# A change to a kernel

A Trainium2 kernel in raw Bass for eight cores. Each change is traced through the code before it is run; then its result is given, and at the end why.

## The reference

~~~python
import jax, jax.numpy as jnp
from jax import lax
import numpy as np
D_MODEL = 2048
BATCH = 4
SEQ = 8192
DEPTH = 1
DEC_BATCH = 1
DEC_SEQ = 16384
PAST_LEN = 128
GRID_W = 64
NA_KH = 8
NA_KW = 16
H_A = 16
DH_A = 64
D_A = H_A * DH_A
H_B = 16
DH_B = 64
D_B = H_B * DH_B
CHUNK = 128
D_MIX = D_A + D_B
D_IN_MIX = 3 * D_A + 2 * D_B
D_FF = 5632
EPS = 1e-6
kernel_name = "hymba_natten_gmlp_macaron_encoder"
def rmsnorm(x, g):
    x32 = x.astype(jnp.float32)
    y = x32 * lax.rsqrt(jnp.mean(x32 * x32, axis=-1, keepdims=True) + EPS)
    return (y * g.astype(jnp.float32)).astype(x.dtype)
def swiglu(h, w_in, w_out):
    gate, up = jnp.split(h @ w_in, 2, axis=-1)
    return (jax.nn.silu(gate) * up) @ w_out
def neighbourhood_attention(q, k, v, rpb):
    b, t, h, dh = q.shape
    rows = t // GRID_W
    kh = min(NA_KH, rows)
    qg = q.reshape(b, rows, GRID_W, h, dh)
    kg = k.reshape(b, rows, GRID_W, h, dh)
    vg = v.reshape(b, rows, GRID_W, h, dh)
    r = jnp.arange(rows)
    row_start = jnp.clip(r - kh // 2, 0, rows - kh)
    key_rows = row_start[:, None] + jnp.arange(kh)[None, :]
    k_blk = jnp.take(kg, key_rows, axis=1)
    v_blk = jnp.take(vg, key_rows, axis=1)
    c = jnp.arange(GRID_W)
    col_start = jnp.clip(c - NA_KW // 2, 0, GRID_W - NA_KW)
    col_off = c[None, :] - c[:, None]
    col_valid = (c[None, :] >= col_start[:, None]) & (c[None, :] < col_start[:, None] + NA_KW)
    row_off = key_rows - r[:, None]
    ri = (row_off + NA_KH - 1)[:, None, :, None]
    ci = (jnp.clip(col_off, -(NA_KW - 1), NA_KW - 1) + NA_KW - 1)[None, :, None, :]
    bias = rpb[:, ri, ci].astype(jnp.float32)
    bias = jnp.where(col_valid[None, :, None, :], bias, -jnp.inf)
    scale = dh ** -0.5
    s = jnp.einsum('brqhd,brkwhd->bhrqkw', qg, k_blk).astype(jnp.float32) * scale + bias
    p = jax.nn.softmax(s.reshape(b, h, rows, GRID_W, kh * GRID_W), axis=-1)
    p = p.reshape(b, h, rows, GRID_W, kh, GRID_W).astype(v.dtype)
    o = jnp.einsum('bhrqkw,brkwhd->brqhd', p, v_blk)
    return o.reshape(b, t, h * dh)
def spatial_gating(u, g, gate_norm, w_s, b_s):
    b, t, _ = u.shape
    g = rmsnorm(g, gate_norm)
    gc = g.reshape(b, t // CHUNK, CHUNK, H_B, DH_B)
    mixed = jnp.einsum('hpq,bcqhd->bcphd', w_s, gc) + b_s.T[None, None, :, :, None]
    return u * mixed.reshape(b, t, D_B)
def encoder_layer(x, ffn1_norm, ffn1_w_in, ffn1_w_out, mix_norm, w_in_mix, q_norm, k_norm,
                  attn_rpb, gate_norm, w_spatial, b_spatial, out_norm_a, out_norm_b, w_out_mix,
                  ffn2_norm, ffn2_w_in, ffn2_w_out, final_norm):
    b, t, _ = x.shape
    x = x + 0.5 * swiglu(rmsnorm(x, ffn1_norm), ffn1_w_in, ffn1_w_out)
    h = rmsnorm(x, mix_norm)
    z = h @ w_in_mix
    q, k, v, u, g = jnp.split(z, [D_A, 2 * D_A, 3 * D_A, 3 * D_A + D_B], axis=-1)
    q = rmsnorm(q.reshape(b, t, H_A, DH_A), q_norm)
    k = rmsnorm(k.reshape(b, t, H_A, DH_A), k_norm)
    v = v.reshape(b, t, H_A, DH_A)
    a = neighbourhood_attention(q, k, v, attn_rpb)
    sg = spatial_gating(jax.nn.gelu(u, approximate=False), jax.nn.gelu(g, approximate=False),
                        gate_norm, w_spatial, b_spatial)
    o = jnp.concatenate([rmsnorm(a, out_norm_a), rmsnorm(sg, out_norm_b)], axis=-1) @ w_out_mix
    x = x + o
    x = x + 0.5 * swiglu(rmsnorm(x, ffn2_norm), ffn2_w_in, ffn2_w_out)
    return rmsnorm(x, final_norm)
def setup_inputs(seed: int = 0) -> dict:
    key = jax.random.key(seed)
    ks = jax.random.split(key, 22)
    f32 = jnp.float32
    def nrm(k, shape, scale):
        return jax.random.normal(k, shape, f32) * scale
    def gain(k, shape):
        return 1.0 + 0.05 * jax.random.normal(k, shape, f32)
    return {
        "x_prompt": nrm(ks[0], (BATCH, SEQ, D_MODEL), 1.0),
        "x_sample": nrm(ks[1], (DEC_BATCH, DEC_SEQ, D_MODEL), 1.0),
        "ffn1_norm": gain(ks[2], (DEPTH, D_MODEL)),
        "ffn1_w_in": nrm(ks[3], (DEPTH, D_MODEL, 2 * D_FF), D_MODEL ** -0.5),
        "ffn1_w_out": nrm(ks[4], (DEPTH, D_FF, D_MODEL), D_FF ** -0.5),
        "mix_norm": gain(ks[5], (DEPTH, D_MODEL)),
        "w_in_mix": nrm(ks[6], (DEPTH, D_MODEL, D_IN_MIX), D_MODEL ** -0.5),
        "q_norm": gain(ks[7], (DEPTH, DH_A)),
        "k_norm": gain(ks[8], (DEPTH, DH_A)),
        "attn_rpb": nrm(ks[9], (DEPTH, H_A, 2 * NA_KH - 1, 2 * NA_KW - 1), 0.1),
        "gate_norm": gain(ks[10], (DEPTH, D_B)),
        "w_spatial": nrm(ks[11], (DEPTH, H_B, CHUNK, CHUNK), CHUNK ** -0.5),
        "b_spatial": gain(ks[12], (DEPTH, H_B, CHUNK)),
        "out_norm_a": gain(ks[13], (DEPTH, D_A)),
        "out_norm_b": gain(ks[14], (DEPTH, D_B)),
        "w_out_mix": nrm(ks[15], (DEPTH, D_MIX, D_MODEL), D_MIX ** -0.5),
        "ffn2_norm": gain(ks[16], (DEPTH, D_MODEL)),
        "ffn2_w_in": nrm(ks[17], (DEPTH, D_MODEL, 2 * D_FF), D_MODEL ** -0.5),
        "ffn2_w_out": nrm(ks[18], (DEPTH, D_FF, D_MODEL), D_FF ** -0.5),
        "final_norm": gain(ks[19], (DEPTH, D_MODEL)),
    }
def reference(x_prompt, x_sample, ffn1_norm, ffn1_w_in, ffn1_w_out, mix_norm, w_in_mix, q_norm,
              k_norm, attn_rpb, gate_norm, w_spatial, b_spatial, out_norm_a, out_norm_b, w_out_mix,
              ffn2_norm, ffn2_w_in, ffn2_w_out, final_norm):
    def run(x):
        for l in range(DEPTH):
            x = encoder_layer(x, ffn1_norm[l], ffn1_w_in[l], ffn1_w_out[l], mix_norm[l], w_in_mix[l],
                              q_norm[l], k_norm[l], attn_rpb[l], gate_norm[l], w_spatial[l],
                              b_spatial[l], out_norm_a[l], out_norm_b[l], w_out_mix[l],
                              ffn2_norm[l], ffn2_w_in[l], ffn2_w_out[l], final_norm[l])
        return x
    y_prompt = run(x_prompt)
    y_sample = run(x_sample)
    return (y_prompt, y_sample)
~~~

## The kernel

This version passes the check below. Parts that the changes do not touch are left out, as marked.

~~~python
import numpy as np
import concourse.bass as bass
import concourse.mybir as mybir
from concourse.bass_utils import run_bass_kernel_spmd
F32 = mybir.dt.float32
BF16 = mybir.dt.bfloat16
AF = mybir.ActivationFunctionType
ALU = mybir.AluOpType
D = 2048
C = 16
DFF = 5632
HC = 44
T = 512
HT = 448
NEG = -30000.0
EPS = 1e-6
# ... lines 17 to 24 left out
class Res:
    __slots__ = ("w", "r", "name")
    def __init__(self, name=""):
        self.w = None
        self.r = {}
        self.name = name
class Sched:
    NDMA = 24
# ... lines 33 to 51 left out
    def _new_sem(self, e):
        self.semgen[e] += 1
        self.sem[e] = self.nc.alloc_semaphore(f"s_{e}_{self.semgen[e]}")
# ... lines 55 to 78 left out
    def op(self, e, fn, reads=(), writes=()):
        self._deps(e, reads, writes)
        inst = fn(self.eng[e])
        if self.cnt[e] >= self.SEM_MAX:
            self._new_sem(e)
        self.cnt[e] += 1
        inst.then_inc(self.sem[e], 1)
        tok = Tok(e, self.sem[e], self.cnt[e], (e, self.semgen[e]))
        for r in reads:
            r.r[e] = tok
        for w in writes:
            w.w = tok
            w.r = {}
        self.last[e] = tok
        self.n_inst += 1
        return tok
    def dma(self, q, out, in_, reads=(), writes=(), after=None):
        self._deps(q, reads, writes)
        if after is not None:
            self._wait(q, after)
        lo, hi = (0, 8) if q == "sp" else (8, self.NDMA)
        i = self.dma_rr_q.get(q, lo)
        self.dma_rr_q[q] = lo + (i + 1 - lo) % (hi - lo)
        key = ("dma", i)
        if self.dma_cnt[i] > 0:
            self._wait(q, Tok("dma", self.dma_sems[i], self.dma_cnt[i] * 16, key))
        inst = self.eng[q].dma_start(out=out, in_=in_)
        self.dma_cnt[i] += 1
        inst.then_inc(self.dma_sems[i], 16)
        tok = Tok("dma", self.dma_sems[i], self.dma_cnt[i] * 16, key)
        for r in reads:
            r.r[key] = tok
        for w in writes:
            w.w = tok
            w.r = {}
        self.n_inst += 1
        return tok
    def all_tokens(self):
        toks = list(self.last.values())
        for i in range(self.NDMA):
            if self.dma_cnt[i] > 0:
                toks.append(Tok("dma", self.dma_sems[i], self.dma_cnt[i] * 16, ("dma", i)))
# ... lines 121 to 128 left out
    def finish(self):
        toks = self.all_tokens()
        for t in toks:
            if t.kind != "sp":
                self._wait("sp", t)
def build_program(NT, tops, bots):
    nc = bass.Bass("TRN2", target_bir_lowering=False)
    S = Sched(nc)
    NTOK_EXT = NT * T + 512
    def dram_in(name, shape, dt=F32):
        return nc.dram_tensor(name, list(shape), dt, kind="ExternalInput").ap()
    def dram_scr(name, shape, dt):
        return nc.dram_tensor(name, list(shape), dt, kind="Internal").ap()
    xin = dram_in("xin", [NT, 128, C * T])
    xh = dram_in("xh", [128, C * HT])
    w1i = dram_in("w1i", [HC, 128, 4096])
    w1o = dram_in("w1o", [16, 128, 5632])
    wfm = dram_in("wfm", [24, 128, 2048])
    wtm = dram_in("wtm", [4, 128, 8192])
    wmo = dram_in("wmo", [16, 128, 2048])
    w2i = dram_in("w2i", [HC, 128, 4096])
    w2o = dram_in("w2o", [16, 128, 5632])
# ... lines 151 to 157 stand in the diff
    y = nc.dram_tensor("y", [NT, 128, C * T], F32, kind="ExternalOutput").ap()
    win_s = [dram_scr(f"win_s{f}", [HC, 128, 4096], BF16) for f in range(2)]
    wout_s = [dram_scr(f"wout_s{f}", [16, 128, 5632], BF16) for f in range(2)]
    wfm_s = dram_scr("wfm_s", [24, 128, 2048], BF16)
    wtm_s = dram_scr("wtm_s", [4, 128, 8192], BF16)
    wmo_s = dram_scr("wmo_s", [16, 128, 2048], BF16)
    tbl_s = dram_scr("tbl_s", [16, 128, 1600], BF16)
    x1_s = dram_scr("x1_s", [NT, 128, C * T], F32)
    q_s = dram_scr("q_s", [NT, 128, 16, T], BF16)
    sg_s = dram_scr("sg_s", [NT, 128, 8 * T], BF16)
# ... lines 168 to 177 left out
    sg_res = [Res() for _ in range(NT)]
# ... lines 179 to 182 left out
    def view(ar, off, dt, shape):
        n = 1
        for s_ in shape:
            n *= s_
        if dt == F32:
            ap = ar[:, off // 4: off // 4 + n]
        else:
            ap = ar[:, off // 4: off // 4 + n // 2].bitcast(BF16)
        if len(shape) == 2:
            ap = ap.rearrange("p (a b) -> p a b", a=shape[0], b=shape[1])
        elif len(shape) == 3:
            ap = ap.rearrange("p (a b c) -> p a b c", a=shape[0], b=shape[1], c=shape[2])
        return ap
# ... lines 196 to 199 left out
    def ps_get(pool="all"):
        lst = PS_POOLS[pool]
        b = lst[ps_rr[pool] % len(lst)]
        ps_rr[pool] += 1
        return psum[b], ps_res[b]
# ... lines 205 to 208 left out
    HIDA = arena("hida", 45056)
    NG = 11
    WRA = arena("wra", NG * 4096)
    MISC = arena("misc", 37 * 1024)
    def allocator(ar, size):
        off = [0]
        def alloc(dt, shape):
            n = 1
            for s_ in shape:
                n *= s_
            nb = (n * (4 if dt == F32 else 2) + 31) // 32 * 32
            ap = view(ar, off[0], dt, shape)
            off[0] += nb
            assert off[0] <= size, off[0]
            return ap
        return alloc
    calloc = allocator(CONST, 18 * 1024)
    onesf = calloc(F32, [128])
# ... lines 227 to 233 stand in the diff
    epsb = calloc(F32, [1])
    const_res = Res("const")
    X = view(XA, 0, F32, [C, T])
    X_res = [Res(f"x{c}") for c in range(C)]
    Hb = [view(HA, 0, BF16, [C, T]), view(HB, 0, BF16, [C, T])]
    Hb_res = [[Res() for c in range(C)] for _ in range(2)]
# ... lines 240 to 246 stand in the diff
    gran_res = [Res(f"ring{i}") for i in range(NG)]
    gpos = [0]
    def ring_get(nbytes):
        n = (nbytes + 4095) // 4096
        if gpos[0] + n > NG:
# ... lines 252 to 256 left out
    def ring_load(src, dst, key, n):
        ap, rs = ring_get(2 * n)
        if first[0]:
            S.dma("pool", ap, src, writes=rs)
            S.dma("sp", dst, ap, reads=rs, writes=[wr(key)])
        else:
            S.dma("sp", ap, dst, reads=[wr(key)], writes=rs)
        return ap, rs
    malloc = allocator(MISC, 37 * 1024)
    SQ = [malloc(F32, [T]) for _ in range(2)]
    SQ_res = [Res() for _ in range(2)]
    ACC = malloc(F32, [T])
    ACC_res = Res()
    RSTD = malloc(F32, [T])
    RSTD_res = Res()
    STMP = [malloc(F32, [T]) for _ in range(2)]
    STMP_res = [Res() for _ in range(2)]
    SGN = malloc(BF16, [8, T])
# ... lines 275 to 294 stand in the diff
    PT = [valloc_b(BF16, [T]) for _ in range(4)]
    PT_res = [Res() for _ in range(4)]
    RSC = valloc_b(F32, [T])
    RSC_res = Res()
    RDEN = valloc_b(F32, [T])
    RDEN_res = Res()
    A32 = valloc_b(F32, [T])
    A32_res = Res()
    ACCA = valloc_b(F32, [T])
    ACCA_res = Res()
# ... lines 305 to 307 left out
    VP = [halloc(BF16, [8, 128]) for _ in range(3)]
# ... lines 309 to 317 left out
    Xc = [X[:, c, :] for c in range(C)]
    def load_x(i):
        for g in range(4):
# ... lines 321 to 323 left out
            else:
                S.dma("pool", X[:, 4 * g:4 * g + 4, 0:HT],
                      xh[:, g * 4 * HT:(g + 1) * 4 * HT].rearrange("p (a b) -> p a b", a=4, b=HT),
                      writes=X_res[4 * g:4 * g + 4])
    load_x(0)
    S.dma("sp", gv, gv_d, writes=[const_res])
    S.dma("sp", bsT.rearrange("p a b -> p (a b)"), bsT_d, writes=[const_res])
    S.op("dve", lambda e: e.memset(onesf, 1.0), writes=[const_res])
    S.op("dve", lambda e: e.memset(epsb, EPS), writes=[const_res])
    S.op("dve", lambda e: e.memset(blockones, 0.0), writes=[const_res])
    S.op("dve", lambda e: e.memset(blockones[0:64, 0:64], 1.0), writes=[const_res])
# ... lines 335 to 350 stand in the diff
    S.dma("sp", k_s[:, :, NT * T + HT:NTOK_EXT], SGN[:, :, 0:64], reads=[SGN_res], writes=[pad_res])
    S.dma("sp", v_s[NT * T + HT:NTOK_EXT, :], SGN[0:64, 0:4, :].rearrange("p a b -> p (a b)"), reads=[SGN_res],
          writes=[pad_res])
    for i in range(NT):
        for o in range(2):
            S.dma("sp", q_s[i][64 - 64 * o:128 - 64 * o, o::2, :], SGN[64 - 64 * o:128 - 64 * o], reads=[SGN_res],
# ... lines 357 to 359 left out
    deferred = []
# ... lines 361 to 363 left out
    for m in range(16):
        deferred.append((wmo_s[m], wmo[m], ("wmo", m)))
    for j in range(HC):
        deferred.append((win_s[1][j], w2i[j], ("win", 1, j)))
    for m in range(16):
        deferred.append((wout_s[1][m], w2o[m], ("wout", 1, m)))
    conv = {"k": 0}
    def conv_step(tok):
        if conv["k"] < len(deferred):
# ... lines 373 to 387 stand in the diff
        r, rr = rstd or (RSTD, RSTD_res)
        S.op("pe", lambda e: e.matmul(ps[:, 0:w], onesf, a[:, 0:w], start=True, stop=True),
             reads=[ar, const_res], writes=[pr])
        S.op("act", lambda e: e.activation(out=r[:, 0:w], in_=ps[:, 0:w], func=AF.Ln, bias=epsb[:, 0:1],
                                           scale=1.0 / Dn),
# ... lines 393 to 418 stand in the diff
            psu, pru = ps_get()
            for kc in range(16):
                S.op("pe", lambda e, kc=kc: e.matmul(psg[:, 0:W], sv[:, 0, kc, :], H[:, kc, 0:W],
                                                     start=(kc == 0), stop=(kc == 15)),
                     reads=sres + [H_res[kc]], writes=[prg])
            for kc in range(16):
                S.op("pe", lambda e, kc=kc: e.matmul(psu[:, 0:W], sv[:, 1, kc, :], H[:, kc, 0:W],
                                                     start=(kc == 0), stop=(kc == 15)),
                     reads=sres + [H_res[kc]], writes=[pru])
            st, sr = STMP[j % 2], STMP_res[j % 2]
            if rstd is None:
                S.op("act", lambda e: e.activation(out=st[:, 0:W], in_=psg[:, 0:W], func=AF.Silu), reads=[prg], writes=[sr])
            else:
                if j == 0:
                    rstd()
                S.op("dve", lambda e: e.tensor_tensor(out=st, in0=psg, in1=RSTD, op=ALU.mult),
                     reads=[prg, RSTD_res], writes=[sr])
                S.op("act", lambda e: e.activation(out=st, in_=st, func=AF.Silu), reads=[sr], writes=[sr])
                S.op("dve", lambda e: e.tensor_tensor(out=st, in0=st, in1=RSTD, op=ALU.mult),
                     reads=[sr, RSTD_res], writes=[sr])
            tok = S.op("dve", lambda e: e.tensor_tensor(out=HID[:, j, 0:W], in0=st[:, 0:W], in1=psu[:, 0:W], op=ALU.mult),
# ... lines 440 to 446 stand in the diff
            sv = slot.rearrange("p (j col) -> p j col", j=44, col=128)
            ps, pr = ps_get("all" if side is None else "m")
            for j in range(HC):
                S.op("pe", lambda e, j=j: e.matmul(ps[:, 0:W], sv[:, j, :], HID[:, j, 0:W], start=(j == 0),
                                                   stop=(j == HC - 1)),
                     reads=sres + [seg[j // 8]], writes=[pr])
                n += 1
                if side is not None and n % every == 0:
                    next(side, None)
# ... lines 456 to 461 stand in the diff
        W = HT if halo else T
        H, H_res = Hb[i % 2], Hb_res[i % 2]
# ... lines 464 to 494 stand in the diff
                continue
            slot, sres = ring_load(wfm[idx], wfm_s[idx], ("wfm", idx), 2048)
            sv = slot.rearrange("p (kc col) -> p kc col", kc=16, col=128)
            ps, pr = ps_get()
            for kc in range(16):
                S.op("pe", lambda e, kc=kc: e.matmul(ps[:, 0:W], sv[:, kc, :], H[:, kc, 0:W],
                                                     start=(kc == 0), stop=(kc == 15)),
                     reads=sres + [H_res[kc]], writes=[pr])
# ... lines 503 to 515 stand in the diff
            for o in range(2):
                S.dma("pool", q_s[i][64 * o:64 * o + 64, o::2, :], QN[64 * o:64 * o + 64], reads=[seg[1], qz_res[i]],
                      writes=[q_res[i]])
            t0 = 256 + i * T
            S.dma("pool", k_s[:, :, t0:t0 + T], KN, reads=[seg[2]], writes=[kv_res[2 * i + 1], kv_res[2 * i + 2]])
        else:
# ... lines 522 to 553 stand in the diff
            else:
# ... lines 555 to 624 stand in the diff
    BOT = [[(3, 0, 8)], [(2, 0, 8)], [(4, 1, 8), (7, 7, 8)], [(5, 3, 8), (6, 5, 8)], [(0, 0, 2), (1, 0, 4)]]
    cnt = {"s": 0}
    def head_loads(i, h):
        edge = i in tops or i in bots
        kv = kv_res[2 * i:2 * i + 4] + [pad_res]
        c = h // 2
        if h == 0 and edge:
            S.dma("pool", WM[i % 2], wmask_d[:, i * 64:(i + 1) * 64], writes=[WM_res[i % 2]])
        if h % 2 == 0:
            S.dma("pool", KP[c % 2], k_s[:, c, i * T:i * T + 2 * T], reads=kv, writes=[KP_res[c % 2]])
# ... lines 635 to 640 left out
    def attn(i):
# ... lines 642 to 646 left out
        for h in range(16):
# ... lines 648 to 650 left out
            vp, vr = VP[h % 3], VP_res[h % 3]
# ... lines 652 to 654 left out
            for bi, bank in enumerate(banks):
                if bi == 2 and h + 2 < 16:
                    head_loads(i, h + 2)
                pss, prs = ps_get("s")
                k = cnt["s"]
                cnt["s"] += 1
                s32, sr = S32[k % 2], S32_res[k % 2]
                pt, pr = PT[k % 4], PT_res[k % 4]
# ... lines 663 to 684 left out
                def pv(offs=offs, pt=pt, pr=pr, hs=hs, vp=vp, vr=vr, bi=bi, last=bi == len(banks) - 1, c=c, o=o, po=po, qo=qo):
# ... lines 686 to 692 left out
                    if last:
                        S.op("act", lambda e: e.activation(out=RSC[qo:qo + 64, :], in_=pso[qo:qo + 64, :], func=AF.Ln),
                             reads=[pro], writes=[RSC_res])
                        S.op("act", lambda e: e.activation(out=RDEN[po:po + 64, :], in_=RSC[qo:qo + 64, :], func=AF.Exp,
                                                           scale=-1.0), reads=[RSC_res], writes=[RDEN_res])
# ... lines 698 to 700 left out
                        if o == 1:
# ... lines 702 to 707 left out
                            else:
                                sq, sqr = SQ[c % 2], SQ_res[c % 2]
# ... lines 710 to 730 left out
    def stage_b(i):
        pss = {}
# ... lines 733 to 744 left out
        def wout_evac(m):
            psa, pra, psb, prb = pss.pop(m)
            st, sr = STMP[m % 2], STMP_res[m % 2]
# ... lines 748 to 756 left out
        if i > 0:
# ... lines 758 to 765 left out
            nxt = 6
        else:
            nxt = 0
# ... lines 769 to 774 left out
        ffn_in(1, H, H_res, T, False, rstd=lambda: norm_rstd(T, D))
        if i + 1 < NT:
            S.dma("pool", SGN.rearrange("p a b -> p (a b)"), sg_s[i + 1], reads=[sg_res[i + 1]], writes=[SGN_res])
            head_loads(i + 1, 0)
            head_loads(i + 1, 1)
            gen = attn(i + 1)
            ffn_out(1, T, gen)
            for _ in gen:
# ... lines 783 to 795 stand in the diff
    head_loads(0, 1)
    for _ in attn(0):
        pass
    for i in range(NT):
        stage_b(i)
    final_rstd()
    for m in range(16):
        final_apply(NT - 1, m)
    S.finish()
# ... lines 805 to 814 stand in the diff
    for kc in range(64):
        for c in range(64):
            cs = min(max(c - 8, 0), 48)
            if cs <= kc < cs + 16:
                col = rpb[:, :, kc - c + 15]
# ... lines 820 to 828 left out
    return np.concatenate([inner.reshape(16, 128, 576), full.reshape(16, 128, 1024)], axis=2)
def window_mask(grow0, NT, seq_of_row):
    m = np.zeros((2, NT, 8, 8), np.float32)
    for i in range(NT):
        for b in range(8):
            G = grow0 + 8 * i + b
            st, ln = seq_of_row(G)
            rs = min(max(G - 4, st), st + ln - 8)
            for j in range(8):
                for a in range(2):
                    Gk = grow0 + 8 * i + 2 * j + a - 4
                    if rs <= Gk < rs + 8:
                        m[a, i, j, b] = 1.0
    full = np.repeat(m[:, None], 64, axis=1).reshape(128, NT * 64)
    return np.ascontiguousarray(full)
def fm_tiles(xt):
# ... lines 845 to 851 stand in the diff
    if grow0 - 4 >= 0:
        halo[0:256] = x_all[t0 - 256:t0]
    if grow0 + 8 * NT + 3 <= nrows_total:
# ... lines 855 to 861 stand in the diff
def prep_weights(ffn1_norm, ffn1_w_in, ffn1_w_out, mix_norm, w_in_mix, q_norm, k_norm, attn_rpb, gate_norm,
                 w_spatial, b_spatial, out_norm_a, out_norm_b, w_out_mix, ffn2_norm, ffn2_w_in, ffn2_w_out, final_norm):
    f32 = np.float32
    def fm(v, n):
        return np.asarray(v, f32).reshape(n, 128).T
    def win(w):
        return np.ascontiguousarray(np.asarray(w, f32).reshape(16, 128, 2, HC, 128).transpose(3, 1, 2, 0, 4)).reshape(HC, 128, 4096)
    def cols(w, n):
        k = w.shape[0] // 128
        m = w.shape[1] // n
        return np.ascontiguousarray(np.asarray(w, f32).reshape(k, 128, m, n).transpose(2, 1, 0, 3)).reshape(m, 128, k * n)
    gv = np.concatenate([
        fm(ffn1_norm[0], 16), fm(mix_norm[0], 16), fm(ffn2_norm[0], 16), fm(final_norm[0], 16),
        fm(out_norm_a[0], 8), fm(out_norm_b[0], 8),
        np.tile(np.asarray(q_norm[0], f32), 2)[:, None], np.tile(np.asarray(k_norm[0], f32), 2)[:, None]], axis=1)
    ggb = np.broadcast_to(np.asarray(gate_norm[0], f32), (128, 1024))
    wsT = np.asarray(w_spatial[0], f32).transpose(2, 0, 1).reshape(128, 16 * 128)
    bs = np.asarray(b_spatial[0], f32)
    bsT = np.repeat(bs.reshape(8, 2, 128), 64, axis=1).transpose(1, 0, 2).reshape(128, 8 * 128)
    wm = w_in_mix[0]
    return dict(
        w1i=win(ffn1_w_in[0]), w1o=cols(ffn1_w_out[0], 128),
        wfm=cols(np.concatenate([wm[:, 0:2048], wm[:, 3072:4096]], axis=1), 128),
        wtm=cols(np.concatenate([wm[:, 2048:3072], wm[:, 4096:5120]], axis=1), 512),
        wmo=cols(w_out_mix[0], 128), w2i=win(ffn2_w_in[0]), w2o=cols(ffn2_w_out[0], 128),
        tbl=bias_table(np.asarray(attn_rpb[0], f32)),
        gv=np.ascontiguousarray(gv, f32), ggb=np.ascontiguousarray(ggb, f32), wsT=np.ascontiguousarray(wsT),
        bsT=np.ascontiguousarray(bsT))
# ... lines 890 to 893 left out
        for st, ln in seqs:
# ... lines 895 to 903 left out
    if NT not in _PROG:
# ... lines 905 to 912 left out
def kernel(x_prompt, x_sample, **w):
# ... lines 914 to 917 left out
    consts = host_consts()
# ... lines 919 to 926 left out
~~~

## The check

Each version is built for the chip and then run in the instruction-level simulator with its race detector on. The run must end, and the outputs must be finite and agree with the reference within bounds. A version can fail by a data race, a semaphore race, a deadlock, NaN or inf, wrong values, a read of memory that it has not written, or a refusal by the build. The simulator fills memory that was never written with NaN and refuses most reads of bytes that still belong to an earlier tile.

## Change 1, to the kernel above

~~~diff
--- before.py
+++ after.py
@@ -151,7 +151,6 @@
     tbl = dram_in("tbl", [16, 128, 1600])
     gv_d = dram_in("gv", [128, 82])
     ggb_d = dram_in("ggb", [128, 1024])
-    hmask_d = dram_in("hmask", [128, 2048])
     wsT_d = dram_in("wsT", [128, 16 * 128])
     bsT_d = dram_in("bsT", [128, 8 * 128])
     wmask_d = dram_in("wmask", [128, NT * 64])
@@ -227,7 +226,7 @@
     blockones = calloc(F32, [128])
     gv = calloc(F32, [82])
     ggb2 = calloc(F32, [2048])
-    ggbE, ggbO = ggb2[:, 0:1024], ggb2[:, 1024:2048]
+    ggb = ggb2[:, 0:1024]
     wb2 = calloc(F32, [2048])
     wsT = view(wb2, 0, BF16, [16, 128])
     bsT = view(wb2, 4096, F32, [8, 128])
@@ -240,7 +239,9 @@
     XR = [[r] for r in X_res]
     HID = view(HIDA, 0, BF16, [HC, T])
     seg = [Res(f"seg{i}") for i in range(6)]
-    GU = view(HIDA, 0, BF16, [8, T])
+    MIXR = view(HIDA, 0, F32, [T])
+    EPT = view(HIDA, 2048, F32, [T])
+    ACCS = view(HIDA, 4096, F32, [T])
     QN = view(HIDA, 8192, BF16, [8, T])
     KN = view(HIDA, 16384, BF16, [8, T])
     SG = view(HIDA, 24576, F32, [8, T])
@@ -275,20 +276,18 @@
     SGN_res = Res()
     SSQ = malloc(F32, [8])
     SSQ_res = Res()
+    RT = malloc(F32, [4])
+    RT_res = Res()
     WM = [malloc(F32, [64]) for _ in range(2)]
     WM_res = [Res() for _ in range(2)]
     tail_a = malloc(F32, [4096])
     valloc_a = allocator(tail_a, 16384)
     GG = valloc_a(F32, [1024])
     GG_res = Res()
-    GNE = valloc_a(BF16, [1024])
-    GNO = valloc_a(BF16, [1024])
-    GN_res = Res()
-    JUNK, JUNK_res = GNE, GN_res
+    GN = [valloc_a(BF16, [1024]) for _ in range(2)] + [view(HIDA, 40960 + 2048 * k, BF16, [1024]) for k in range(2)]
+    GN_res = [Res(), Res(), seg[5], seg[5]]
     VTOK = [valloc_a(BF16, [8, 4, 64]) for _ in range(2)]
     VTOK_res = [Res() for _ in range(2)]
-    GTMP = STMP[0].rearrange("p (a b) -> p a b", a=4, b=128)
-    GTMP_res = STMP_res[0]
     valloc_b = allocator(tail_a, 16384)
     S32 = [valloc_b(F32, [T]) for _ in range(2)]
     S32_res = [Res() for _ in range(2)]
@@ -335,16 +334,9 @@
     S.op("dve", lambda e: e.memset(blockones[64:128, 64:128], 1.0), writes=[const_res])
     S.op("dve", lambda e: e.tensor_scalar(out=gv[:, 80:81], in0=gv[:, 80:81], scalar1=0.125, scalar2=None,
                                           op0=ALU.mult), reads=[const_res], writes=[const_res])
-    ht = HIDA[:, 0:1024]
-    hm = HIDA[:, 2048:4096]
     hw = HIDA[:, 6144:8192]
-    S.dma("sp", ht, ggb_d, writes=[seg[0]])
-    S.dma("sp", hm, hmask_d, writes=[seg[1]])
+    S.dma("sp", ggb, ggb_d, writes=[const_res])
     S.dma("sp", hw, wsT_d, writes=[seg[3]])
-    S.op("dve", lambda e: e.tensor_tensor(out=ggbE, in0=ht, in1=hm[:, 0:1024], op=ALU.mult),
-         reads=[seg[0], seg[1]], writes=[const_res])
-    S.op("dve", lambda e: e.tensor_tensor(out=ggbO, in0=ht, in1=hm[:, 1024:2048], op=ALU.mult),
-         reads=[seg[0], seg[1]], writes=[const_res])
     S.op("dve", lambda e: e.tensor_copy(out=wsT.rearrange("p a b -> p (a b)"), in_=hw),
          reads=[seg[3]], writes=[const_res])
     S.op("dve", lambda e: e.memset(SGN, 0.0), writes=[SGN_res])
@@ -373,15 +365,16 @@
             dst, src, key = deferred[conv["k"]]
             conv["k"] += 1
             S.dma("pool", dst, src, writes=[wr(key)], after=tok)
-    def norm_stat(c, x_ap, xr):
+    def norm_stat(c, x_ap, xr, acc=None):
         w = x_ap.shape[-1]
+        a, ar = acc or (ACC, ACC_res)
         if c == 0:
-            S.op("act", lambda e: e.activation(out=ACC[:, 0:w], in_=x_ap, func=AF.Square), reads=xr, writes=[ACC_res])
+            S.op("act", lambda e: e.activation(out=a[:, 0:w], in_=x_ap, func=AF.Square), reads=xr, writes=[ar])
         else:
             sq, sr = SQ[c % 2], SQ_res[c % 2]
             S.op("act", lambda e: e.activation(out=sq[:, 0:w], in_=x_ap, func=AF.Square), reads=xr, writes=[sr])
-            S.op("dve", lambda e: e.tensor_tensor(out=ACC[:, 0:w], in0=ACC[:, 0:w], in1=sq[:, 0:w], op=ALU.add),
-                 reads=[sr, ACC_res], writes=[ACC_res])
+            S.op("dve", lambda e: e.tensor_tensor(out=a[:, 0:w], in0=a[:, 0:w], in1=sq[:, 0:w], op=ALU.add),
+                 reads=[sr, ar], writes=[ar])
     def norm_rstd(w, Dn, acc=None, rstd=None, pool="all"):
         ps, pr = ps_get(pool)
         a, ar = acc or (ACC, ACC_res)
@@ -393,26 +386,14 @@
              reads=[pr, const_res], writes=[rr])
         S.op("act", lambda e: e.activation(out=r[:, 0:w], in_=r[:, 0:w], func=AF.Exp, scale=-0.5),
              reads=[rr], writes=[rr])
-    def norm_apply(c, x_ap, xr, gcol0, out, ores):
+    def norm_apply(c, x_ap, xr, gcol0, out, ores, rstd=None):
         w = x_ap.shape[-1]
+        rs, rr = rstd or (RSTD, RSTD_res)
         S.op("dve", lambda e: e.scalar_tensor_tensor(out=out, in0=x_ap, scalar=gv[:, gcol0 + c:gcol0 + c + 1],
-                                                     in1=RSTD[:, 0:w], op0=ALU.mult, op1=ALU.mult),
-             reads=xr + [RSTD_res, const_res], writes=ores)
-    def norm_finish(xs, xres, gcol0, outs, ores, Dn):
-        norm_rstd(xs[0].shape[-1], Dn)
-        for c in range(len(xs)):
-            norm_apply(c, xs[c], xres[c], gcol0, outs[c], ores[c])
-    def fm_norm(xs, xres, gcol0, outs, ores, Dn, stats_done=False):
-        if not stats_done:
-            for c in range(len(xs)):
-                norm_stat(c, xs[c], xres[c])
-        norm_finish(xs, xres, gcol0, outs, ores, Dn)
-    deferred_tail = []
+                                                     in1=rs[:, 0:w], op0=ALU.mult, op1=ALU.mult),
+             reads=xr + [rr, const_res], writes=ores)
     def ffn_in(f, H, H_res, W, pace, rstd=None):
         for j in range(HC):
-            if j == 4:
-                while deferred_tail:
-                    deferred_tail.pop(0)()
             slot, sres = ring_load([w1i, w2i][f][j], win_s[f][j], ("win", f, j), 4096)
             sv = slot.rearrange("p (gu kc col) -> p gu kc col", gu=2, kc=16, col=128)
             psg, prg = ps_get()
@@ -440,7 +421,7 @@
                        reads=[sr, pru], writes=[seg[j // 8]])
             if pace and j % 5 == 4:
                 conv_step(tok)
-    def ffn_out(f, W, side=None, every=7):
+    def ffn_out(f, W, side=None, every=7, hnext=None):
         n = 0
         for m in range(16):
             slot, sres = ring_load([w1o, w2o][f][m], wout_s[f][m], ("wout", f, m), 5632)
@@ -456,6 +437,10 @@
             S.op("dve", lambda e: e.scalar_tensor_tensor(out=Xc[m][:, 0:W], in0=ps[:, 0:W], scalar=0.5,
                                                          in1=Xc[m][:, 0:W], op0=ALU.mult, op1=ALU.add),
                  reads=[pr, X_res[m]], writes=[X_res[m]])
+            if hnext is not None:
+                hn, hr = hnext
+                S.op("act", lambda e: e.activation(out=hn[:, m, 0:W], in_=Xc[m][:, 0:W], func=AF.Copy,
+                                                   scale=gv[:, 16 + m:17 + m]), reads=[X_res[m], const_res], writes=[hr[m]])
             norm_stat(m, Xc[m][:, 0:W], [X_res[m]])
     def stage_a(i):
         halo = i == NT
@@ -464,31 +449,106 @@
         HN, HN_res = Hb[(i + 1) % 2], Hb_res[(i + 1) % 2]
         WN = HT if i + 1 == NT else T
         ffn_in(0, H, H_res, W, 1 <= i < NT)
-        ffn_out(0, W)
+        ffn_out(0, W, hnext=(H, H_res))
         if not halo:
             for g in range(4):
                 S.dma("pool", x1_s[i][:, g * 4 * T:(g + 1) * 4 * T], X[:, 4 * g:4 * g + 4, :].rearrange("p a b -> p (a b)"),
                       reads=X_res[4 * g:4 * g + 4], writes=[x1_res[i][g]])
-        fm_norm([x[:, 0:W] for x in Xc], XR, 16, [H[:, c, 0:W] for c in range(C)], [[r] for r in H_res], D, stats_done=True)
-        if not halo:
             load_x(i + 1)
         nxt = [Xc[c][:, 0:WN] for c in range(C)]
+        nblk = [min(128, W - b * 128) for b in range(4)]
+        def mix_stats():
+            ps, pr = ps_get()
+            pt, ptr = ps_get()
+            S.op("pe", lambda e: e.matmul(ps[:, 0:W], onesf, ACC[:, 0:W], start=True, stop=True),
+                 reads=[ACC_res, const_res], writes=[pr])
+            for b in range(4):
+                M = nblk[b]
+                S.op("pe", lambda e, b=b, M=M: e.matmul(pt[0:M, b:b + 1], ACC[:, b * 128:b * 128 + M], onesf[:, 0:1],
+                                                        start=True, stop=True), reads=[ACC_res, const_res], writes=[ptr])
+            for M, lo, hi in ([(128, 0, 4)] if W == T else [(128, 0, 3), (nblk[3], 3, 4)]):
+                S.op("act", lambda e, M=M, lo=lo, hi=hi: e.activation(out=RT[0:M, lo:hi], in_=pt[0:M, lo:hi], func=AF.Ln,
+                                                                      bias=epsb[0:M, 0:1], scale=1.0 / D),
+                     reads=[ptr, const_res], writes=[RT_res])
+                S.op("act", lambda e, M=M, lo=lo, hi=hi: e.activation(out=RT[0:M, lo:hi], in_=RT[0:M, lo:hi], func=AF.Exp,
+                                                                      scale=-0.5), reads=[RT_res], writes=[RT_res])
+            S.op("act", lambda e: e.activation(out=MIXR[:, 0:W], in_=ps[:, 0:W], func=AF.Ln, bias=epsb[:, 0:1],
+                                               scale=1.0 / D), reads=[pr, const_res], writes=[seg[0]])
+            S.op("act", lambda e: e.activation(out=MIXR[:, 0:W], in_=MIXR[:, 0:W], func=AF.Exp, scale=-0.5),
+                 reads=[seg[0]], writes=[seg[0]])
+            S.op("dve", lambda e: e.tensor_scalar(out=EPT[:, 0:W], in0=ps[:, 0:W], scalar1=EPS / D, scalar2=EPS * EPS,
+                                                  op0=ALU.mult, op1=ALU.add), reads=[pr], writes=[seg[0]])
+        def tm_weights(a):
+            svs, srs = [], []
+            for t in range(2):
+                s, r = ring_load(wtm[a + t], wtm_s[a + t], ("wtm", a + t), 8192)
+                svs.append(s.rearrange("p (kc col) -> p kc col", kc=16, col=512))
+                srs.append(r)
+            return svs, srs
+        def tm_proj(blk, svs, srs):
+            M = nblk[blk]
+            pss = []
+            for t in range(2):
+                ps, pr = ps_get()
+                for kc in range(16):
+                    S.op("pe", lambda e, kc=kc: e.matmul(ps[0:M], H[:, kc, blk * 128:blk * 128 + M], svs[t][:, kc, :],
+                                                         start=(kc == 0), stop=(kc == 15)),
+                         reads=srs[t] + [H_res[kc]], writes=[pr])
+                pss.append((ps, pr))
+            return pss
+        def g_gate(blk, pss):
+            gn, gr = GN[blk], GN_res[blk]
+            for t in range(2):
+                ps, pr = pss[t]
+                S.op("act", lambda e: e.activation(out=GG[:, t * 512:(t + 1) * 512], in_=ps, func=AF.Gelu,
+                                                   scale=RT[:, blk:blk + 1]), reads=[pr, RT_res], writes=[GG_res])
+            S.op("act", lambda e: e.activation(out=gn, in_=GG, func=AF.Square, accum_out=SSQ[:, 0:1]),
+                 reads=[GG_res], writes=[gr, SSQ_res])
+            S.op("act", lambda e: e.activation(out=SSQ[:, 1:2], in_=SSQ[:, 0:1], func=AF.Sqrt, bias=epsb[:, 0:1],
+                                               scale=1.0 / 1024), reads=[SSQ_res, const_res], writes=[SSQ_res])
+            S.op("dve", lambda e: e.reciprocal(out=SSQ[:, 2:3], in_=SSQ[:, 1:2]), reads=[SSQ_res], writes=[SSQ_res])
+            S.op("dve", lambda e: e.scalar_tensor_tensor(out=gn, in0=GG, scalar=SSQ[:, 2:3], in1=ggb,
+                                                         op0=ALU.mult, op1=ALU.mult),
+                 reads=[GG_res, SSQ_res, const_res], writes=[gr])
+        def g_spatial(blk):
+            gn, gr = GN[blk], GN_res[blk]
+            for c4 in range(2):
+                ps, pr = ps_get()
+                for cc in range(4):
+                    c = c4 * 4 + cc
+                    for o in range(2):
+                        S.op("pe", lambda e, c=c, cc=cc, o=o: e.matmul(
+                            ps[64 * o:64 * o + 64, cc * 128:(cc + 1) * 128], gn[:, c * 128 + 64 * o:c * 128 + 64 * o + 64],
+                            wsT[:, 2 * c + o, :], start=True, stop=True), reads=[gr, const_res], writes=[pr])
+                S.op("dve", lambda e: e.tensor_tensor(out=SG[:, c4 * 4:(c4 + 1) * 4, blk * 128:(blk + 1) * 128],
+                                                      in0=ps.rearrange("p (a b) -> p a b", a=4, b=128),
+                                                      in1=bsT[:, c4 * 4:(c4 + 1) * 4, :], op=ALU.add),
+                     reads=[pr, const_res], writes=[seg[3 + c4]])
         chain = []
         def qk_chain(ps, pr, sq, sr, kd, c):
             ps2, pr2 = ps_get()
+            rs, rr = STMP[c % 2], STMP_res[c % 2]
             S.op("pe", lambda e: e.matmul(ps2[:, 0:W], blockones, sq[:, 0:W], start=True, stop=True),
                  reads=[sr, const_res], writes=[pr2])
-            S.op("act", lambda e: e.activation(out=RSTD[:, 0:W], in_=ps2[:, 0:W], func=AF.Ln, bias=epsb[:, 0:1],
-                                               scale=1.0 / 64),
-                 reads=[pr2, const_res], writes=[RSTD_res])
-            S.op("act", lambda e: e.activation(out=RSTD[:, 0:W], in_=RSTD[:, 0:W], func=AF.Exp, scale=-0.5),
-                 reads=[RSTD_res], writes=[RSTD_res])
+            S.op("dve", lambda e: e.scalar_tensor_tensor(out=rs[:, 0:W], in0=ps2[:, 0:W], scalar=1.0 / 64, in1=EPT[:, 0:W],
+                                                         op0=ALU.mult, op1=ALU.add), reads=[pr2, seg[0]], writes=[rr])
+            S.op("act", lambda e: e.activation(out=rs[:, 0:W], in_=rs[:, 0:W], func=AF.Ln), reads=[rr], writes=[rr])
+            S.op("act", lambda e: e.activation(out=rs[:, 0:W], in_=rs[:, 0:W], func=AF.Exp, scale=-0.5),
+                 reads=[rr], writes=[rr])
             dstb = QN if kd == "q" else KN
             dres = seg[1] if kd == "q" else seg[2]
             gcol = 80 if kd == "q" else 81
             S.op("dve", lambda e: e.scalar_tensor_tensor(out=dstb[:, c, 0:W], in0=ps[:, 0:W], scalar=gv[:, gcol:gcol + 1],
-                                                         in1=RSTD[:, 0:W], op0=ALU.mult, op1=ALU.mult),
-                 reads=[pr, RSTD_res, const_res], writes=[dres])
+                                                         in1=rs[:, 0:W], op0=ALU.mult, op1=ALU.mult),
+                 reads=[pr, rr, const_res], writes=[dres])
+        if not halo:
+            svs, srs = tm_weights(2)
+            pss = tm_proj(0, svs, srs)
+            mix_stats()
+            for blk in range(4):
+                g_gate(blk, pss)
+                if blk < 3:
+                    pss = tm_proj(blk + 1, svs, srs)
         for idx in range(24):
             kd, c = ("q", "k", "u")[idx // 8], idx % 8
             if halo and kd != "k":
@@ -503,13 +563,25 @@
             if kd == "u":
                 while chain:
                     qk_chain(*chain.pop(0))
-                S.op("act", lambda e: e.activation(out=GU[:, c, :], in_=ps, func=AF.Gelu), reads=[pr], writes=[seg[0]])
+                st, sr = STMP[c % 2], STMP_res[c % 2]
+                S.op("dve", lambda e: e.tensor_tensor(out=st, in0=ps, in1=MIXR, op=ALU.mult), reads=[pr, seg[0]], writes=[sr])
+                S.op("act", lambda e: e.activation(out=st, in_=st, func=AF.Gelu), reads=[sr], writes=[sr])
+                S.op("dve", lambda e: e.tensor_tensor(out=SG[:, c, :], in0=SG[:, c, :], in1=st, op=ALU.mult),
+                     reads=[sr, seg[3 + c // 4]], writes=[seg[3 + c // 4]])
+                norm_stat(c, SG[:, c, :], [seg[3 + c // 4]], (ACCS, seg[0]))
             else:
+                if halo and c == 0:
+                    mix_stats()
                 sq, sr = SQ[c % 2], SQ_res[c % 2]
                 S.op("act", lambda e: e.activation(out=sq[:, 0:W], in_=ps[:, 0:W], func=AF.Square), reads=[pr], writes=[sr])
                 if chain:
                     qk_chain(*chain.pop(0))
                 chain.append((ps, pr, sq, sr, kd, c))
+                if kd == "q" and c % 2 == 1:
+                    g_spatial(c // 2)
+            if not halo and idx >= 9:
+                for n in ((idx - 9,) if idx < 23 else (14, 15)):
+                    norm_stat(n, nxt[n], XR[n])
         while chain:
             qk_chain(*chain.pop(0))
         if not halo:
@@ -522,32 +594,29 @@
             S.dma("pool", k_s[:, :, 0:256], KN[:, :, 0:256], reads=[seg[2]], writes=[kv_res[0]])
             S.dma("pool", k_s[:, :, NT * T + 256:NT * T + HT], KN[:, :, 256:HT], reads=[seg[2], pad_res],
                   writes=[kv_res[2 * NT + 1]])
-        def tm_weights(a):
-            svs, srs = [], []
-            for t in range(2):
-                s, r = ring_load(wtm[a + t], wtm_s[a + t], ("wtm", a + t), 8192)
-                svs.append(s.rearrange("p (kc col) -> p kc col", kc=16, col=512))
-                srs.append(r)
-            return svs, srs
         svs, srs = tm_weights(0)
         for blk in range(4):
-            M = min(128, W - blk * 128)
+            M = nblk[blk]
             vt, vr = VTOK[blk % 2], VTOK_res[blk % 2]
+            pss = tm_proj(blk, svs, srs)
+            if not halo and blk == 0:
+                norm_rstd(WN, D)
+                norm_rstd(T, 1024, (ACCS, seg[0]), (MIXR, seg[0]))
             for t in range(2):
-                ps, pr = ps_get()
-                for kc in range(16):
-                    S.op("pe", lambda e, kc=kc: e.matmul(ps[0:M], H[:, kc, blk * 128:blk * 128 + M], svs[t][:, kc, :],
-                                                         start=(kc == 0), stop=(kc == 15)),
-                         reads=srs[t] + [H_res[kc]], writes=[pr])
+                ps, pr = pss[t]
                 vdst = vt[0:M, 4 * t:4 * t + 4, 0:4:3, :]
                 vsrc = ps[0:M].rearrange("p (a b d) -> p a b d", a=4, b=2, d=64)
                 if t == 0:
-                    S.op("act", lambda e: e.activation(out=vdst, in_=vsrc, func=AF.Copy), reads=[pr], writes=[vr])
+                    S.op("act", lambda e: e.activation(out=vdst, in_=vsrc, func=AF.Copy, scale=RT[0:M, blk:blk + 1]),
+                         reads=[pr, RT_res], writes=[vr])
                 else:
-                    S.op("dve", lambda e: e.tensor_copy(out=vdst, in_=vsrc), reads=[pr], writes=[vr])
-                if not halo:
-                    for c in (4 * blk + 2 * t, 4 * blk + 2 * t + 1):
-                        norm_stat(c, nxt[c], XR[c])
+                    S.op("dve", lambda e: e.tensor_scalar(out=vdst, in0=vsrc, scalar1=RT[0:M, blk:blk + 1], scalar2=None,
+                                                          op0=ALU.mult), reads=[pr, RT_res], writes=[vr])
+            if not halo:
+                for c in range(4 * blk, 4 * blk + 4):
+                    norm_apply(c, nxt[c], XR[c], 0, HN[:, c, 0:WN], [HN_res[c]])
+                for c in ((), (0, 1, 2), (3, 4, 5), (6, 7))[blk]:
+                    norm_apply(c, SG[:, c, :], [seg[3 + c // 4]], 72, SGN[:, c, :], [SGN_res], (MIXR, seg[0]))
             if not halo:
                 t0 = 256 + i * T + blk * 128
                 gran = 2 * i + 1 + blk // 2
@@ -555,70 +624,11 @@
                 t0 = blk * 128 if blk < 2 else NT * T + blk * 128
                 gran = 0 if blk < 2 else 2 * NT + 1
             S.dma("pool", v_s[t0:t0 + M, :], vt[0:M].rearrange("p a b d -> p (a b d)"), reads=[vr, pad_res], writes=[kv_res[gran]])
-        if halo:
+        if not halo:
+            S.dma("pool", sg_s[i], SGN.rearrange("p a b -> p (a b)"), reads=[SGN_res], writes=[sg_res[i]])
+        else:
             while conv["k"] < len(deferred):
                 conv_step(None)
-            return
-        svs, srs = tm_weights(2)
-        def g_proj(blk):
-            pss = []
-            for t in range(2):
-                ps, pr = ps_get()
-                for kc in range(16):
-                    S.op("pe", lambda e, kc=kc: e.matmul(ps, H[:, kc, blk * 128:(blk + 1) * 128], svs[t][:, kc, :],
-                                                         start=(kc == 0), stop=(kc == 15)),
-                         reads=srs[t] + [H_res[kc]], writes=[pr])
-                pss.append((ps, pr))
-            return pss
-        def g_gate(blk, pss):
-            for t in range(2):
-                ps, pr = pss[t]
-                S.op("act", lambda e: e.activation(out=GG[:, t * 512:(t + 1) * 512], in_=ps, func=AF.Gelu),
-                     reads=[pr], writes=[GG_res])
-            S.op("act", lambda e: e.activation(out=JUNK, in_=GG, func=AF.Square, accum_out=SSQ[:, 0:1]),
-                 reads=[GG_res], writes=[JUNK_res, SSQ_res])
-            S.op("act", lambda e: e.activation(out=SSQ[:, 1:2], in_=SSQ[:, 0:1], func=AF.Sqrt, bias=epsb[:, 0:1],
-                                               scale=1.0 / 1024), reads=[SSQ_res, const_res], writes=[SSQ_res])
-            S.op("dve", lambda e: e.reciprocal(out=SSQ[:, 2:3], in_=SSQ[:, 1:2]), reads=[SSQ_res], writes=[SSQ_res])
-            S.op("dve", lambda e: e.scalar_tensor_tensor(out=GNE, in0=GG, scalar=SSQ[:, 2:3], in1=ggbE,
-                                                         op0=ALU.mult, op1=ALU.mult),
-                 reads=[GG_res, SSQ_res, const_res], writes=[GN_res])
-            S.op("dve", lambda e: e.scalar_tensor_tensor(out=GNO, in0=GG, scalar=SSQ[:, 2:3], in1=ggbO,
-                                                         op0=ALU.mult, op1=ALU.mult),
-                 reads=[GG_res, SSQ_res, const_res], writes=[GN_res])
-            for c4 in range(2):
-                ps, pr = ps_get()
-                for cc in range(4):
-                    c = c4 * 4 + cc
-                    S.op("pe", lambda e, c=c, cc=cc: e.matmul(ps[:, cc * 128:(cc + 1) * 128], GNE[:, c * 128:(c + 1) * 128],
-                                                              wsT[:, 2 * c, :], start=True, stop=False),
-                         reads=[GN_res, const_res], writes=[pr])
-                    S.op("pe", lambda e, c=c, cc=cc: e.matmul(ps[:, cc * 128:(cc + 1) * 128], GNO[:, c * 128:(c + 1) * 128],
-                                                              wsT[:, 2 * c + 1, :], start=False, stop=True),
-                         reads=[GN_res, const_res], writes=[pr])
-                S.op("dve", lambda e: e.tensor_tensor(out=GTMP, in0=ps.rearrange("p (a b) -> p a b", a=4, b=128),
-                                                      in1=bsT[:, c4 * 4:(c4 + 1) * 4, :], op=ALU.add),
-                     reads=[pr, const_res], writes=[GTMP_res])
-                S.op("dve", lambda e: e.tensor_tensor(out=SG[:, c4 * 4:(c4 + 1) * 4, blk * 128:(blk + 1) * 128], in0=GTMP,
-                                                      in1=GU[:, c4 * 4:(c4 + 1) * 4, blk * 128:(blk + 1) * 128], op=ALU.mult),
-                     reads=[GTMP_res, seg[0]], writes=[seg[3], seg[4]])
-        pss_cur = g_proj(0)
-        for blk in range(4):
-            pss_next = g_proj(blk + 1) if blk < 3 else None
-            if blk == 0:
-                norm_rstd(WN, D)
-            g_gate(blk, pss_cur)
-            pss_cur = pss_next
-            for c in range(4 * blk, 4 * blk + 4):
-                norm_apply(c, nxt[c], XR[c], 0, HN[:, c, 0:WN], [HN_res[c]])
-        sg_x = [SG[:, c, :] for c in range(8)]
-        sg_r = [[seg[3]]] * 4 + [[seg[4]]] * 4
-        for c in range(8):
-            norm_stat(c, sg_x[c], sg_r[c])
-        def tail(i=i):
-            norm_finish(sg_x, sg_r, 72, [SGN[:, c, :] for c in range(8)], [[SGN_res]] * 8, 1024)
-            S.dma("pool", sg_s[i], SGN.rearrange("p a b -> p (a b)"), reads=[SGN_res], writes=[sg_res[i]])
-        deferred_tail.append(tail)
     H, H_res = Hb[0], Hb_res[0]
     INNER = [[(3, 0, 8)], [(4, 1, 8), (7, 7, 8)], [(5, 3, 8), (6, 5, 8)], [(2, 0, 6), (0, 0, 2)], [(1, 0, 4)]]
     TOP = [[(3, 0, 8)], [(4, 0, 8)], [(5, 0, 8)], [(2, 0, 6), (0, 0, 2)], [(1, 0, 4), (6, 5, 8), (7, 7, 8)]]
@@ -783,13 +793,15 @@
                 pass
         else:
             ffn_out(1, T)
-    Hc = [H[:, c, :] for c in range(C)]
-    HR = [[r] for r in H_res]
-    fm_norm(Xc, XR, 0, Hc, HR, D)
+    for c in range(C):
+        norm_stat(c, Xc[c], XR[c])
+    norm_rstd(T, D)
+    for c in range(C):
+        norm_apply(c, Xc[c], XR[c], 0, H[:, c, :], [H_res[c]])
     for i in range(NT + 1):
         stage_a(i)
         first[0] = False
-    assert not deferred_tail and conv["k"] == len(deferred)
+    assert conv["k"] == len(deferred)
     S.barrier()
     S.dma("pool", SGN.rearrange("p a b -> p (a b)"), sg_s[0], reads=[sg_res[0]], writes=[SGN_res])
     head_loads(0, 0)
@@ -805,10 +817,7 @@
     build_program.stats = (S.n_inst, S.n_wait)
     return nc
 def host_consts():
-    f = np.arange(1024)
-    even = ((f // 64) % 2 == 0).astype(np.float32)
-    hmask = np.concatenate([np.broadcast_to(even, (128, 1024)), np.broadcast_to(1.0 - even, (128, 1024))], axis=1)
-    return np.ascontiguousarray(hmask)
+    return None
 def bias_table(rpb):
     inner = np.full((16, 2, 64, 9, 64), NEG, np.float32)
     full = np.full((16, 2, 64, 16, 64), NEG, np.float32)
@@ -845,7 +854,6 @@
     n = xt.shape[0] // T
     return np.ascontiguousarray(xt.reshape(n, T, C, 128).transpose(0, 3, 2, 1)).reshape(n, 128, C * T)
 def make_core_inputs(x_all, NT, grow0, seq_of_row, nrows_total, wts, consts):
-    hmask = consts
     t0 = grow0 * 64
     own = x_all[t0:t0 + NT * T]
     halo = np.zeros((HT, D), np.float32)
@@ -855,7 +863,7 @@
         halo[256:HT] = x_all[t0 + NT * T:t0 + NT * T + HT - 256]
     d = dict(wts)
     d.update(xin=fm_tiles(own), xh=np.ascontiguousarray(halo.reshape(HT, C, 128).transpose(2, 1, 0)).reshape(128, C * HT),
-             hmask=hmask, wmask=window_mask(grow0, NT, seq_of_row))
+             wmask=window_mask(grow0, NT, seq_of_row))
     return d
 def unpack_y(yt, NT):
     return yt.reshape(NT, 128, C, T).transpose(0, 3, 2, 1).reshape(NT * T, D)
~~~

### Trace

1. The diff, hunk by hunk.
 - The `hmask` input goes.
 - `ggbE`/`ggbO` become `ggb = ggb2[:, 0:1024]`.
 - `GU` goes; `MIXR`, `EPT` and `ACCS` take HIDA bytes 0–6144.
 - `RT` (4 floats) joins MISC; `GNE`/`GNO` become `GN[0..3]`, the last two at HIDA 40960 and 43008; `GTMP` and `JUNK` go.
 - Setup loads `ggb` by DMA under `const_res`.
 - `norm_stat` takes `acc`, `norm_apply` takes `rstd`; `fm_norm`, `norm_finish` and `deferred_tail` go.
 - `ffn_out` takes `hnext`, writing unnormalised x·g into H.
 - `stage_a` gains `mix_stats`, `tm_proj` and `g_spatial`, and `g_gate` is rewritten; g moves ahead of q/k, and q/k, u and v are rescaled.
 - `nxt` statistics move into the idx loop; the sg norm moves into the v loop.
 - The initial norm is written out; the host drops the mask.

2. Space. MISC limit is 37888 bytes. SQ 4096, ACC 2048, RSTD 2048, STMP 4096, SGN 8192 make 20480. SSQ 32, RT 32, WM 512 bring 21056, and `tail_a` 16384 gives 37440. Inside `tail_a`: GG 4096, two GN 4096, two VTOK 8192, which is 16384 exactly. It fits.

3. HIDA overlap. `HID` is 44 chunks of 1024 bytes, `seg[j // 8]` covering 8192 each. MIXR, EPT and ACCS lie in seg0, QN in seg1, KN in seg2. SG spans 24576–40960, so chunks 0–3 are seg3 and 4–7 seg4, matching `seg[3 + c // 4]` and `seg[3 + c4]`. GN[2] and GN[3] span 40960–45056, which is seg5 (j = 40..43), and are registered under `seg[5]`. Each new access names the Res that the `ffn_out` matmuls read and the next `ffn_in` writes, so WAR and WAW are registered.

4. Does the algebra hold? H is x1·g without rstd. For q, normalising r·z gives z / sqrt(mean(z²) + eps/r²), and eps/r² = eps·(sum/D + eps). `EPT` is `ps * EPS/D + EPS*EPS`, the same value. `ps2/64 + EPT` then Ln and Exp(-0.5) gives the factor. The g and v projections have tokens on partitions and use `RT[:, blk]`; u has tokens along the free axis and uses `MIXR`. For a zero halo row the argument is 1e-12, Ln is finite, the factor is 1e6, and it multiplies 0. No inf arises.

5. Who writes RT, MIXR and EPT before first use? For a normal tile `mix_stats()` follows `tm_proj(0)` and precedes `g_gate(0)`. In the halo it is called at k, c = 0, before the first `qk_chain`, and RT is read only later by v. The halo has W = 448, nblk = 128,128,128,64; columns 0–2 are read on 128 rows and column 3 on `0:64`, exactly what the matmuls wrote. The four N=1 matmuls in `pt` each have `start=True`; the Trainium skill's PSUM page says that clears bits, not data, so earlier columns survive.

6. Do ACT and DVE read one bank together in `mix_stats`? ACT reads `ps` into MIXR, then Exp rewrites MIXR; DVE reads `ps` into EPT. Reads alone may not order them, and the skill's PSUM page says a read against a read collides. But EPT is `writes=[seg[0]]`, last written by that Exp, so DVE comes after the ACT read. In `qk_chain`, `ps2` is read by DVE alone, and the DVE read of `ps` follows ACT's Square through sq, ps2 and rs.

7. PSUM rotation: can a bank be handed out again before its consumer is emitted? The pool definition is left out; eight banks exist. At q1: ps = n, ps2 for q0 = n+1, spatial n+2 and n+3, q2's ps n+4, ps2 for q1 n+5, then q1's ps is consumed. In v blk 0 the two projections hold n, n+1 while two `norm_rstd` calls take n+2, n+3. In g blk 0, n and n+1 are held while `mix_stats` takes n+2, n+3. The halo opening holds ps n over two stat banks, k1's ps and one ps2. The deepest span is six.

8. SQ sharing: a pending chain entry keeps `SQ[c % 2]` while `norm_stat(n)` writes `SQ[n % 2]`. At idx 9, c = 1 holds SQ[1] and n = 0 writes ACC directly. At idx 10, c = 2 holds SQ[0], n = 1 uses SQ[1]. At idx 15, c = 7 holds SQ[1], n = 6 uses SQ[0]. Since n = idx − 9, the parities are always opposite. At idx 16 the chain is drained before u's own `norm_stat`. A shift by one would have been fatal; this one is safe. idx 23 does n = 14, 15, completing all 16.

9. `g_spatial`. It runs at q c = 1,3,5,7 for blk 0..3, after every `g_gate`, filling all SG columns before u. Output partitions are `64 * o`, M = 64, whole quadrants, N = 128; four cc fill 512 columns of one bank. All are single `start=True, stop=True` matmuls, so no partial sum can be lost. Head 2c+o takes features c·128+64o and `wsT[:, 2 * c + o, :]`, the same pairing as the old even/odd masks selected.

10. The sg norm. ACCS begins at c = 0 by a write and adds through c = 7. `norm_rstd(T, 1024, (ACCS, ..), (MIXR, ..))` overwrites MIXR after u's last use, ordered by seg0. SGN chunks (0,1,2), (3,4,5), (6,7) cover eight; gv column 72 is `out_norm_b`. The DMA to `sg_s[i]` reads SGN_res after them.

11. H and X lifetimes. `ffn_out` writes `hn[:, m, 0:W]` after `ffn_in` has emitted all H reads, with `hr[m]` registered. X reads by `hnext`, Square and the x1 DMA precede `load_x(i + 1)`, which names X_res. ACC is restarted at idx 9, after `mix_stats` read it; RSTD is made at v blk 0 from all 16 chunks before the applies.

12. Ring: `tm_weights` takes 4+4 of 11 granules, and no `ring_get` falls before its last `tm_proj`, in g or v. The first pass still loads each wtm index once. Dependencies all point backward in emission order, so removing the tail closure makes no cycle.

13. Operands. Copy with a `[P,1]` scale on ACT, Gelu with scale, and `tensor_scalar` from PSUM with a pointer scalar are legal by the skill's ScalarE and VectorE pages; no DVE op has two PSUM tensors. `ggb` is written by DMA under `const_res` before `g_gate` reads it. Removed helper names have no user in the printed lines; some lines are left out.

14. Forecast: every traced place closes. The riskiest new access is the `nxt` statistics sharing SQ with the pending chain, closed by `for n in ((idx - 9,) if idx < 23 else (14, 15))` and its opposite parity. A pass is expected.

Verdict before the run: it passes the check (chance of passing: 87 in 100).

### Result

The version passed the check.

## Why change 1 passed

A near version produced NaN or inf:

~~~text
NonfiniteError: dt.float32@misc_set+5776:[[9472, 128], [1, 512]]_acted has 461 nonfinite elements, 0.70343017578125%
~~~

From that version to this one:

~~~diff
--- before.py
+++ after.py
@@ -580,6 +580,7 @@
                 if kd == "q" and c % 2 == 1:
                     g_spatial(c // 2)
-            if not halo and idx >= 8:
-                norm_stat(idx - 8, nxt[idx - 8], XR[idx - 8])
+            if not halo and idx >= 9:
+                for n in ((idx - 9,) if idx < 23 else (14, 15)):
+                    norm_stat(n, nxt[n], XR[n])
         while chain:
             qk_chain(*chain.pop(0))
~~~

The tightest place is the sharing of `SQ`. A q/k entry waits in `chain` with its squares in `SQ[c % 2]` until `qk_chain` runs under the next idx, while `norm_stat(n, ...)` for the next tile writes `SQ[n % 2]`. The passing line `for n in ((idx - 9,) if idx < 23 else (14, 15))` makes n = c - 1 over idx 9 to 15, so n takes the other buffer (n = 0 writes `ACC` only).

With `idx - 8`, n = c. From idx 9 to 15 the next tile's squares replace the pending k squares of chunks 1 to 7 before `blockones` sums them. Each access is ordered through `SQ_res`, so the detector has no race to report; the contents are wrong.

The message fits. Offset 5776, counted in floats, is `S32[1]`: `tail_a` begins at 5264 and `S32[0]` takes 512. The second half of `GG` has the same address and width, but the lines that differ spoil only k squares, which never reach `g_gate`. Wrong k factors reach the attention scores. Likely the worst squares are zero halo columns: only `EPT`, near 1e-6, then remains under the inverse root, a factor near 1000, and the exponential overflows. The message does not name that step. The deciding rule comes from the code: a buffer held for later use must not be refilled first.

On a chip. No chip run of this version is shown, and a pass in the simulator leaves that open.

The trace in hindsight. The forecast was right. Step 8 decided it: it tested idx 9, 10, 15, 16 and 23, found opposite parity, and said "A shift by one would have been fatal", which is the near version's fault. Recounts agree: 37440 of 37888 bytes, a deepest span of six banks, sixteen statistics (fourteen over idx 9 to 22, two at idx 23). Step 7 rests partly on the left-out pool definition and step 13 on printed lines alone; the passing run found no failure from either in the simulator.

To carry over. When statistics work is moved into a loop that holds entries for a later trip, compare the index parity of every writer of the shared double buffer with that of the pending entry; ordered accesses do not protect its contents.
